# A change to a kernel

A Trainium2 kernel in Tile for eight cores. Each change is traced through the code before it is run; then its result is given, and at the end why.

## The inputs

From the reference program:

~~~python
D_MODEL = 2048
BATCH = 1
SEQ = 512
DEPTH = 1
CHUNK = 64
QBLOCK = 128
FOX_HEADS = 16
FOX_HEAD_DIM = 64
FOX_WIDTH = FOX_HEADS * FOX_HEAD_DIM
MLA_HEADS = 8
MLA_NOPE_DIM = 128
MLA_ROPE_DIM = 64
MLA_V_DIM = 128
MLA_Q_LORA = 512
MLA_KV_LORA = 256
MLA_QK_DIM = MLA_NOPE_DIM + MLA_ROPE_DIM
MLA_WIDTH = MLA_HEADS * MLA_V_DIM
ROPE_THETA = 10000.0
D_FF = 4 * D_MODEL
LN_EPS = 1e-5
RMS_EPS = 1e-6
N_ADA = 6
IN_SPLITS = (3 * FOX_WIDTH, FOX_HEADS, MLA_Q_LORA, MLA_KV_LORA, MLA_ROPE_DIM, D_MODEL, D_MODEL)
D_IN = sum(IN_SPLITS)
kernel_name = 'hybrid_fox_mla_sqrelu_block'
_drawn_inputs = setup_float32
def setup_float32(seed: int = 0) -> dict:
    key = jax.random.key(0)
    ks = jax.random.split(key, 24)
    beta = (8.0 * DEPTH) ** -0.25
    f32 = jnp.float32
    def nrm(k, shape, fan_in, mult=1.0):
        return jax.random.normal(k, shape, f32) * (fan_in ** -0.5) * mult
    def gain(k, shape):
        return 1.0 + 0.02 * jax.random.normal(k, shape, f32)
    def bias(k, shape):
        return 0.02 * jax.random.normal(k, shape, f32)
    return {
        'x': jax.random.normal(ks[0], (BATCH, SEQ, D_MODEL), f32),
        'c': jax.random.normal(ks[1], (BATCH, D_MODEL), f32),
        'w_ada': nrm(ks[2], (DEPTH, D_MODEL, N_ADA * D_MODEL), D_MODEL),
        'b_ada': bias(ks[3], (DEPTH, N_ADA * D_MODEL)),
        'w_in': nrm(ks[4], (DEPTH, D_MODEL, D_IN), D_MODEL),
        'b_forget': jax.random.uniform(ks[5], (DEPTH, FOX_HEADS), f32, minval=1.0, maxval=5.0),
        'g_q_norm': gain(ks[6], (DEPTH, MLA_Q_LORA)),
        'w_q_up': nrm(ks[7], (DEPTH, MLA_Q_LORA, MLA_HEADS * MLA_QK_DIM), MLA_Q_LORA),
        'g_kv_norm': gain(ks[8], (DEPTH, MLA_KV_LORA)),
        'w_kv_up': nrm(ks[9], (DEPTH, MLA_KV_LORA, MLA_HEADS * (MLA_NOPE_DIM + MLA_V_DIM)), MLA_KV_LORA),
        'w_branch_fox': nrm(ks[10], (DEPTH, FOX_WIDTH, D_MODEL), FOX_WIDTH),
        'w_branch_mla': nrm(ks[11], (DEPTH, MLA_WIDTH, D_MODEL), MLA_WIDTH),
        'w_out': nrm(ks[12], (DEPTH, D_MODEL, D_MODEL), D_MODEL, beta),
        'ln1_g': gain(ks[13], (DEPTH, D_MODEL)),
        'ln1_b': bias(ks[14], (DEPTH, D_MODEL)),
        'w_mlp_up': nrm(ks[15], (DEPTH, D_MODEL, D_FF), D_MODEL),
        'w_mlp_down': nrm(ks[16], (DEPTH, D_FF, D_MODEL), D_FF, beta),
        'ln2_g': gain(ks[17], (DEPTH, D_MODEL)),
        'ln2_b': bias(ks[18], (DEPTH, D_MODEL)),
    }
def setup_float32(seed=0):
    import zlib
    import numpy as np
    out = dict(_drawn_inputs(seed))
    spreads = {}
    factors = {'g_q_norm': 8.0,
     'w_q_up': 3.512,
     'g_kv_norm': 8.0,
     'ln1_g': 2.758,
     'ln1_b': 2.81,
     'ln2_g': 2.83,
     'ln2_b': 2.843}
    for name, (base, spread) in spreads.items():
        noise = np.random.default_rng([zlib.crc32(name.encode()), seed]).standard_normal(out[name].shape)
        drawn = base * np.exp(spread * noise) if base else spread * noise
        out[name] = __import__('jax').numpy.asarray(drawn.astype(out[name].dtype))
    for name, factor in factors.items():
        out[name] = (out[name] * factor).astype(out[name].dtype)
    return out
def setup_inputs():
    return {k: jnp.asarray(v).astype(jnp.bfloat16) for k, v in setup_float32(0).items()}
~~~

## The kernel

This version passes the check below.

~~~python
import math
import numpy as np
import ml_dtypes
from concourse import bass, mybir
F32 = mybir.dt.float32
BF = mybir.dt.bfloat16
ACT = mybir.ActivationFunctionType
ALU = mybir.AluOpType
AX = mybir.AxisListType
GROUPS = [list(range(8))]
ALL = ("core_a", "core_b", "hbm")
P = 128
D = 2048
S = 512
ALPHA = 2.0 ** 0.25
LN_EPS = 1e-5
RMS_EPS = 1e-6
CW = 106
MLA_SCALE = 192.0 ** -0.5
def input_shard_spec():
    return {
        "x": (None, None, ALL),
        "w_q_up": (None, None, ALL),
        "w_kv_up": (None, None, ALL),
        "w_branch_fox": (None, None, ALL),
        "w_branch_mla": (None, None, ALL),
        "w_out": (None, None, ALL),
        "w_mlp_up": (None, None, ALL),
        "w_mlp_down": (None, ALL, None),
        "ln1_g": (None, ALL),
        "ln1_b": (None, ALL),
        "ln2_g": (None, ALL),
        "ln2_b": (None, ALL),
    }
def _const_tables():
    bf = ml_dtypes.bfloat16
    ident = np.eye(P, dtype=np.float32)
    q = np.arange(P)[:, None]
    k = np.arange(P)[None, :]
    mask_f = np.where(k <= q, 0.0, -1e30)
    mask_m = np.where(k // 64 <= q // 64, 0.0, -1e30)
    g = CW * np.arange(8)[:, None] + np.arange(P)[None, :]
    valid = np.arange(P)[None, :] < CW
    isq = ((g >= 16) & (g < 528) & valid).astype(np.float32)
    iskv = ((g >= 528) & (g < 784) & valid).astype(np.float32)
    mats = [ident, mask_f, mask_m]
    sel = np.zeros((P, P), np.float32)
    rot = np.zeros((P, P), np.float32)
    for i in range(64):
        p = 528 + 256 + i - 7 * CW
        for h in (0, 64):
            sel[p, h + i] = 1.0
            if i >= 32:
                rot[p, h + i - 32] = -1.0
            else:
                rot[p, h + i + 32] = 1.0
    mats += [sel, rot]
    pos = np.arange(S, dtype=np.float32)
    inv = (10000.0 ** (-np.arange(0, 64, 2, dtype=np.float32) / 64)).astype(np.float32)
    ang = inv[:, None] * pos[None, :]
    cos = np.concatenate([np.cos(ang)] * 2, 0)
    sin = np.concatenate([np.sin(ang)] * 2, 0)
    tabs = np.stack([np.concatenate([cos, cos], 0), np.concatenate([sin, sin], 0), np.concatenate([cos, sin], 0)], 1)
    return (
        np.ascontiguousarray(np.stack(mats, 1)).astype(bf),
        np.ascontiguousarray(tabs).astype(bf),
        np.eye(16, dtype=np.float32),
        np.ascontiguousarray(np.stack([isq.T, iskv.T], 2)[:CW]).astype(bf),
        np.ones((8 * CW,), bf),
    )
def kernel(tc, ins, outs):
    nc = tc.nc
    mats_np, tabs_np, eye16_np, own_np, one_np = _const_tables()
    mats_d = nc.inline_tensor(mats_np, name="mats")
    tabs_d = nc.inline_tensor(tabs_np, name="tabs")
    eye_d = nc.inline_tensor(eye16_np, name="eye16")
    own_d = nc.inline_tensor(own_np, name="own")
    one_d = nc.inline_tensor(one_np, name="onevec")
    gcat = nc.dram_tensor("gcat", [8 * CW], BF)
    out = outs[0]
    with tc.sbuf_pool(name="main", bufs=1) as MP, tc.psum_pool(name="ps", bufs=1) as PS:
        def ring(shape, dtype, name):
            return MP.tile(shape, dtype, name=name, tag="w", bufs=20)
        def vring(shape, dtype, name):
            return MP.tile(shape, dtype, name=name, tag="v", bufs=7)
        def gbuf(name):
            return MP.tile([P, 8, 512], BF, name=name, tag="g8", bufs=4)
        def t(shape, dtype, name, bufs=1, tag=None):
            return MP.tile(shape, dtype, name=name, tag=tag or name, bufs=bufs)
        def f2(shape, dtype, name):
            return MP.tile(shape, dtype, name=name, tag="f2", bufs=8)
        def psA(shape, dtype=F32, name="psa"):
            return PS.tile(shape, dtype, name=name, tag="A", bufs=4)
        def psS(shape, dtype=F32, name="pss"):
            return PS.tile(shape, dtype, name=name, tag="S", bufs=2)
        def psT(shape, dtype=BF, name="pst"):
            return PS.tile(shape, dtype, name=name, tag="T", bufs=2)
        def exchange(dst, src, stream=None, **kw):
            with tc.collective(replica_groups=GROUPS, shared_outs=[dst], sems=1, stream=stream) as cc:
                (recv,) = cc.sems
                inc = cc.remote_dma_broadcast_einops(dst, src, remote_sem=recv, **kw)
                cc.wait_inc(recv, inc, acquire=[dst])
        mm = nc.tensor.matmul
        V = nc.vector
        A = nc.scalar
        GP = nc.gpsimd
        EN = mybir.EngineType
        A.preload_act_table_set("natural_log_exp_and_others")
        pid = nc.sync.partition_id()
        paced = []
        def wload(dst, src, eng=None):
            d = (eng or nc.sync).dma_start(out=dst, in_=src)
            depth = 4 if len(paced) < 5 else 3 if len(paced) < 12 else 2
            if len(paced) >= depth:
                tc.add_manual_dep(d.ins, paced[-depth].ins.name,
                                  mybir.DependencyInfo(mybir.DependencyClass.Sync, mybir.DependencyReason.DATA), reason="paced load")
            paced.append(d)
            return d
        def load_ada(v):
            tiles = []
            src = ins["w_ada"][0, :, bass.ds(pid * 256 + v * D, 256)].rearrange("(p k) c -> p k c", k=16)
            for h in range(2):
                a = ring([P, 8, 256], BF, f"ada{v}_{h}")
                wload(a[:], src[:, 8 * h:8 * h + 8, :])
                tiles.append(a)
            return tiles
        held = {}
        def load_win(col, width, name):
            wt = ring([P, 16, width], BF, name)
            held[name] = wload(wt[:], ins["w_in"][0, :, bass.ds(col, width)].rearrange("(k p) c -> p k c", p=P))
            return wt
        ada = {}
        ms_region = tc.manual_schedule(engines={EN.SP, EN.PE, EN.DVE, EN.Activation})
        ms_region.__enter__()
        mats = t([P, 5, P], BF, "mats_sb")
        A.dma_start(out=mats[:, 0:1, :], in_=mats_d[:, 0:1, :])
        ident = mats[:, 0, :]
        xo = t([P, 4, 256], BF, "xo")
        A.dma_start(out=xo[:], in_=ins["x"][0].rearrange("(b p) d -> p b d", p=P))
        cT = t([P, 16], BF, "cT")
        A.dma_start(out=cT[:], in_=ins["c"][0, :].rearrange("(p k) -> p k", p=P))
        rows = t([8, 256], BF, "rows")
        GP.dma_start(out=gcat[0:16], in_=one_d[0:16])
        GP.dma_start(out=gcat[784:848], in_=one_d[784:848])
        GP.dma_start(out=gcat[16:528], in_=ins["g_q_norm"][0, :])
        GP.dma_start(out=gcat[528:784], in_=ins["g_kv_norm"][0, :])
        ada[1] = load_ada(1)
        nc.sync.dma_start(out=rows[0:6, :], in_=ins["b_ada"][0].rearrange("(v d) -> v d", v=6)[:, bass.ds(pid * 256, 256)])
        nc.sync.dma_start(out=rows[6:7, :], in_=ins["ln1_g"][:, :])
        nc.sync.dma_start(out=rows[7:8, :], in_=ins["ln1_b"][:, :])
        wc = load_win(pid * CW + 3072, CW, "wc")
        ada[0] = load_ada(0)
        held["ada0"] = paced[-2]
        bfor = t([16, 1], BF, "bfor")
        nc.sync.dma_start(out=bfor[:], in_=ins["b_forget"][0, :].unsqueeze(1))
        own = t([CW, 1, 2], BF, "own")
        nc.sync.dma_start(out=own[:], in_=own_d[:, bass.ds(pid, 1), :])
        gown = t([CW, 1], BF, "gown")
        nc.sync.dma_start(out=gown[:], in_=gcat[bass.ds(pid * CW, CW)].unsqueeze(1))
        onehot = t([P, 2], F32, "onehot")
        nc.sync.dma_start(out=onehot[64:80, :], in_=eye_d[:, bass.ds(pid * 2, 2)])
        nc.sync.dma_start(out=onehot[96:112, :], in_=eye_d[:, bass.ds(pid * 2, 2)])
        wk = load_win(pid * P + 1024, P, "wk")
        wq = load_win(pid * P, P, "wq")
        wv = load_win(pid * P + 2048, P, "wv")
        nc.sync.dma_start(out=mats[:, 1:5, :], in_=mats_d[:, 1:5, :])
        ones_bf = t([P, P], BF, "ones_bf")
        V.memset(ones_bf[:], 1.0)
        epsc = t([P, 2], F32, "epsc")
        V.memset(epsc[:, 0:1], LN_EPS)
        V.memset(epsc[:, 1:2], LN_EPS / ALPHA ** 2)
        ones_row = f2([16, S], F32, "ones_row")
        V.memset(ones_row[:], 1.0)
        qa = [t([112, S], BF, f"qa{h}") for h in range(2)]
        ka = [t([112, S], BF, f"ka{h}") for h in range(2)]
        for h in range(2):
            GP.memset(qa[h][64:96, :], 0.0)
            GP.memset(ka[h][64:96, :], 0.0)
        wqu = t([P, 5, 256], BF, "wqu")
        wkv = t([P, 4, 256], BF, "wkv")
        GP.memset(wqu[:, 0, :], 0.0)
        GP.memset(wkv[:, 0, :], 0.0)
        GP.memset(wkv[:, 3, :], 0.0)
        th = t([P, 16], F32, "th")
        A.activation(th[:], cT[:], ACT.Exp, scale=-1.0)
        sc = t([P, 16], F32, "sc")
        V.tensor_scalar(out=sc[:], in0=th[:], scalar1=1e30, scalar2=1.0, op0=ALU.min, op1=ALU.add)
        V.reciprocal(sc[:], sc[:])
        V.tensor_tensor(out=sc[:], in0=sc[:], in1=cT[:], op=ALU.mult)
        scb = t([P, 16, 2], BF, "scb")
        V.tensor_copy(scb[:, :, 0], sc[:])
        V.tensor_tensor(out=scb[:, :, 1], in0=sc[:], in1=scb[:, :, 0], op=ALU.subtract)
        xt = t([P, 2, S], BF, "xt")
        xps = []
        for j in range(2):
            xp = psT([P, S], BF, "xp")
            for b in range(4):
                nc.tensor.transpose(out=xp[:, b * P:(b + 1) * P], in_=xo[:, b, j * P:(j + 1) * P], identity=ident)
            xps.append(xp)
        def mod_cols(vs, name):
            ps = psS([P, len(vs), 2, 2], F32, name + "p")
            for i, v in enumerate(vs):
                for j in range(2):
                    for k in range(16):
                        mm(ps[:, i, j, :], ada[v][k // 8][:, k % 8, j * P:(j + 1) * P], scb[:, k, :], start=k == 0, stop=k == 15)
            sums = t([P, len(vs), 2], F32, name)
            V.tensor_reduce(out=sums[:], in_=ps[:], axis=AX.X, op=ALU.add)
            return sums
        vps = psS([P, 2, 8], BF, "vps")
        for j in range(2):
            nc.tensor.transpose(out=vps[:, j, :], in_=rows[:, j * P:(j + 1) * P], identity=mats[0:8, 0, 0:8])
        vec = t([P, 2, 8], F32, "vec")
        V.tensor_copy(vec[:], vps[:])
        xT = []
        def send_x(j):
            V.tensor_copy(xt[:, j, :], xps[j][:])
            xg = gbuf(f"xT{j}")
            exchange(xg[:], xt[:, j, :], stream=f"h{j}", repeat="R p f -> S p R f")
            xT.append(xg)
        def send_mod(v, name):
            mps = mod_cols((v,), f"mod{v}")
            ms = t([P, 2], F32, f"ms{v}")
            last = V.scalar_tensor_tensor(out=ms[:], in0=mps[:, 0, :], scalar=float(v), in1=vec[:, :, v], op0=ALU.add, op1=ALU.add)
            g = t([P, 8, 2], F32, f"mg{v}")
            exchange(g[:], ms[:], stream="st", repeat="R p f -> S p R f")
            return g, last
        send_x(0)
        mgs, last = send_mod(1, "scale")
        tc.add_manual_dep(held["ada0"].ins, last.ins.name,
                          mybir.DependencyInfo(mybir.DependencyClass.Sync, mybir.DependencyReason.DATA), reason="exchanges first")
        send_x(1)
        gof = t([CW, 1], F32, "gof")
        V.tensor_copy(gof[:], gown[:])
        whi = ring([P, 16, CW], BF, "whi")
        wlo = ring([P, 16, CW], BF, "wlo")
        pc = psA([P, S], name="pc")
        pk = psA([P, S], name="pk")
        pq = psA([P, S], name="pq")
        DTS = [2 * r + j for j in range(2) for r in range(8)]
        def split_w(j, q):
            ds4 = slice(8 * q + j, 8 * q + 8, 2)
            wf = f2([P, 4, CW], F32, "wf")
            V.tensor_tensor(out=wf[:], in0=wc[:, ds4, :], in1=mgs[:, 4 * q:4 * q + 4, j:j + 1].broadcast_to([P, 4, CW]), op=ALU.mult)
            A.copy(whi[:, ds4, :], wf[:])
            V.tensor_tensor(out=wlo[:, ds4, :], in0=wf[:], in1=whi[:, ds4, :], op=ALU.subtract)
        def c_part(j, rs=range(8)):
            for r in rs:
                dt = 2 * r + j
                mm(pc[0:CW, :], whi[:, dt, :], xT[j][:, r, :], start=dt == 0, stop=False)
                mm(pc[0:CW, :], wlo[:, dt, :], xT[j][:, r, :], start=False, stop=dt == 15)
        uT = [vring([P, 4, S], BF, f"uT{j}") for j in range(4)]
        def U(dt):
            return uT[2 * (dt % 2) + dt // 8][:, dt // 2 % 4, :]
        def make_u(j, q):
            for r in range(4 * q, 4 * q + 4):
                dt = 2 * r + j
                s1 = mgs[:, r, j:j + 1]
                s2 = mgh[:, r, j:j + 1]
                if r % 4 < 2:
                    V.tensor_scalar(out=U(dt), in0=xT[j][:, r, :], scalar1=s1, scalar2=s2, op0=ALU.mult, op1=ALU.add)
                else:
                    A.activation(U(dt), xT[j][:, r, :], ACT.Identity, bias=s2, scale=s1)
        def kq_part(w, p, j):
            for r in range(8):
                dt = 2 * r + j
                mm(p[:], w[:, dt, :], U(dt), start=dt == 0, stop=dt == 15)
        wks = [f2([P, 8, P], BF, f"wks{j}") for j in range(2)]
        def scale_wk(j):
            for q in range(2):
                V.tensor_tensor(out=wks[j][:, 4 * q:4 * q + 4, :], in0=wk[:, 8 * q + j:8 * q + 8:2, :],
                                in1=mgs[:, 4 * q:4 * q + 4, j:j + 1].broadcast_to([P, 4, P]), op=ALU.mult)
        def k_part(j):
            for r in range(8):
                mm(pk[:], wks[j][:, r, :], xT[j][:, r, :], start=j + r == 0, stop=j * r == 7)
        def shift_bias(w, n, name):
            bp = psS([P, 2], F32, name + "p")
            for dt in range(16):
                mm(bp[0:n, :], w[:, dt, :], shl[:, dt // 2, dt % 2, :], start=dt == 0, stop=dt == 15)
            b = t([n, 1], F32, name)
            V.tensor_reduce(out=b[:], in_=bp[0:n, :], axis=AX.X, op=ALU.add)
            return b
        split_w(0, 0)
        split_w(0, 1)
        split_w(1, 0)
        split_w(1, 1)
        c_part(0)
        c_part(1, range(0, 4))
        mgh, _ = send_mod(0, "shift")
        c_part(1, range(4, 8))
        scale_wk(0)
        scale_wk(1)
        shl = t([P, 8, 2, 2], BF, "shl")
        V.tensor_copy(shl[:, :, :, 0], mgh[:])
        V.tensor_tensor(out=shl[:, :, :, 1], in0=mgh[:], in1=shl[:, :, :, 0], op=ALU.subtract)
        make_u(0, 0)
        k_part(0)
        cb = shift_bias(wc, CW, "cb")
        cv = f2([CW, S], F32, "cv")
        V.tensor_scalar(out=cv[:], in0=pc[0:CW, :], scalar1=cb[:], scalar2=gof[:], op0=ALU.add, op1=ALU.mult)
        chi = t([CW, S], BF, "cs")
        A.copy(chi[:], cv[:])
        clo = t([CW, S], BF, "rkv")
        V.tensor_tensor(out=clo[:], in0=cv[:], in1=chi[:], op=ALU.subtract)
        csq = f2([CW, S], BF, "csq")
        A.activation(csq[:], pc[0:CW, :], ACT.Square, bias=cb[:])
        cgh = gbuf("cgh")
        cgl = gbuf("cgl")
        exchange(cgh[0:CW], chi[:], stream="h0", repeat="R p f -> S p R f")
        make_u(0, 1)
        rsp = psS([P, 4, 2], F32, "rsp")
        for b in range(4):
            mm(rsp[:, b, :], csq[:, b * P:(b + 1) * P], own[:, 0, :], start=True, stop=True)
        rss = t([P, 8], F32, "rss")
        V.tensor_copy(rss[:], rsp[:].rearrange("p a b -> p (a b)"))
        rsg = t([P, 8, 8], F32, "rsg")
        exchange(rsg[:], rss[:], stream="st", repeat="R p f -> S p R f")
        exchange(cgl[0:CW], clo[:], stream="h1", repeat="R p f -> S p R f")
        k_part(1)
        kb = shift_bias(wk, P, "kb")
        make_u(1, 0)
        make_u(1, 1)
        kq_part(wq, pq, 0)
        kq_part(wq, pq, 1)
        for h in range(2):
            for base in (64, 96):
                GP.tensor_copy(qa[h][base:base + 16, :], onehot[base:base + 16, h:h + 1].broadcast_to([16, S]))
        nc.sync.dma_start(out=wqu[16:CW, 0, 0:192], in_=ins["w_q_up"][0, 0:90, :])
        nc.sync.dma_start(out=wqu[0:CW, 1:4, 0:192], in_=ins["w_q_up"][0, 90:408, :].rearrange("(r p) c -> p r c", p=CW))
        nc.sync.dma_start(out=wqu[0:104, 4, 0:192], in_=ins["w_q_up"][0, 408:512, :])
        nc.sync.dma_start(out=wkv[104:CW, 0, :], in_=ins["w_kv_up"][0, 0:2, :])
        nc.sync.dma_start(out=wkv[0:CW, 1:3, :], in_=ins["w_kv_up"][0, 2:214, :].rearrange("(r p) c -> p r c", p=CW))
        nc.sync.dma_start(out=wkv[0:42, 3, :], in_=ins["w_kv_up"][0, 214:256, :])
        tabs = t([P, 3, S], BF, "tabs_sb")
        nc.sync.dma_start(out=tabs[:], in_=tabs_d[:])
        wg = []
        for s in range(2):
            src = ins["w_in"][0, :, bass.ds(pid * 256 + 3920 + s * D, 256)].rearrange("(k p) c -> p k c", p=P)
            for h in range(2):
                w = ring([P, 8, 256], BF, f"wg{s}_{h}")
                wload(w[:], src[:, 8 * h:8 * h + 8, :])
                wg.append(w)
        bc4 = t([P, 5, 256], BF, "bc4")
        for i, nme in enumerate(("ln1_g", "ln1_b", "ln2_g", "ln2_b")):
            nc.sync.dma_start(out=bc4[:, i, :], in_=ins[nme][0, :].partition_broadcast(P))
        nc.sync.dma_start(out=bc4[:, 4, :], in_=ins["b_ada"][0, bass.ds(pid * 256 + 5 * D, 256)].partition_broadcast(P))
        wbr = []
        for nme in ("w_branch_fox", "w_branch_mla"):
            w = ring([P, 8, 256], BF, nme)
            wload(w[:], ins[nme][0].rearrange("(k p) c -> p k c", p=P))
            wbr.append(w)
        wo = []
        for h in range(2):
            w = ring([P, 8, 256], BF, f"wo{h}")
            wload(w[:], ins["w_out"][0, h * 1024:(h + 1) * 1024, :].rearrange("(k p) c -> p k c", p=P))
            wo.append(w)
        for v in (2, 4, 3, 5):
            ada[v] = load_ada(v)
        w1 = []
        for h in range(8):
            w = ring([P, 2, 1024], BF, f"w1_{h}")
            wload(w[:], ins["w_mlp_up"][0, h * 256:(h + 1) * 256, :].rearrange("(k p) c -> p k c", p=P))
            w1.append(w)
        w2 = []
        for h in range(8):
            w = ring([P, D], BF, f"w2_{h}")
            held[f"w2_{h}"] = wload(w[:], ins["w_mlp_down"][0, h * P:(h + 1) * P, :])
            w2.append(w)
        tg = [vring([P, 4, 256], F32, f"tg{h}") for h in range(2)]
        gps = {}
        def gates_mm(half, s, j, part=None):
            hs = slice(half * 256, half * 256 + 256)
            if j == 0 and not part:
                gps[half, s] = psA([P, 2, 256], name="gp")
            gp = gps[half, s]
            for dt in range(16) if part is None else range(8 * part, 8 * part + 8):
                mm(gp[:, j, :], wg[2 * s + dt // 8][:, dt % 8, j * P:(j + 1) * P], U(dt)[:, hs],
                   start=dt == 0, stop=dt == 15)
        def gates_act(half, s):
            ge = f2([P, 2, 256], F32, "ge")
            A.activation(ge[:], gps[half, s][:], ACT.Exp, scale=-1.0)
            V.tensor_scalar(out=ge[:], in0=ge[:], scalar1=1e18, scalar2=None, op0=ALU.min)
            A.activation(ge[:], ge[:], ACT.Ln, bias=1.0)
            A.activation(tg[half][:, 2 * s:2 * s + 2, :], ge[:], ACT.Exp, scale=-1.0)
        def gates(half, s):
            gates_mm(half, s, 0)
            gates_mm(half, s, 1)
            gates_act(half, s)
        nbf = t([16, 1], F32, "nbf")
        V.tensor_scalar(out=nbf[:], in0=bfor[:], scalar1=-1.0, scalar2=None, op0=ALU.mult)
        fy = f2([16, S], F32, "fy")
        V.tensor_scalar(out=fy[:], in0=cgh[0:16, 0, :], scalar1=-1.0, scalar2=nbf[:], op0=ALU.mult, op1=ALU.add)
        fa = f2([16, S], F32, "fa")
        A.activation(fa[:], fy[:], ACT.Abs)
        A.activation(fa[:], fa[:], ACT.Exp, scale=-1.0)
        A.activation(fa[:], fa[:], ACT.Ln, bias=1.0)
        for h in range(2):
            V.tensor_scalar(out=ka[h][0:64, :], in0=pk[64 * h:64 * h + 64, :], scalar1=kb[64 * h:64 * h + 64, :], scalar2=None, op0=ALU.add)
        for h in range(2):
            A.activation(qa[h][0:64, :], pq[64 * h:64 * h + 64, :], ACT.Copy, scale=0.125)
        pv = psA([P, 4, P], name="pv")
        for b in range(4):
            for dt in range(16):
                mm(pv[:, b, :], U(dt)[:, b * P:(b + 1) * P], wv[:, dt, :], start=dt == 0, stop=dt == 15)
        rtot = t([P, 4, 2], F32, "rtot")
        V.tensor_reduce(out=rtot[:].rearrange("p a b -> p (a b)"), in_=rsg[:].rearrange("p r f -> p f r"), axis=AX.X, op=ALU.add)
        V.tensor_scalar(out=rtot[:, :, 0], in0=rtot[:, :, 0], scalar1=1.0 / (512 * MLA_SCALE ** 2),
                        scalar2=RMS_EPS / MLA_SCALE ** 2, op0=ALU.mult, op1=ALU.add)
        V.tensor_scalar(out=rtot[:, :, 1], in0=rtot[:, :, 1], scalar1=1.0 / 256, scalar2=RMS_EPS, op0=ALU.mult, op1=ALU.add)
        rroot = t([P, 4, 2], F32, "rroot")
        A.activation(rroot[:], rtot[:], ACT.Ln)
        A.activation(rroot[:], rroot[:], ACT.Exp, scale=-0.5)
        rhi = t([P, 4, 2], BF, "rhi")
        V.tensor_copy(rhi[:], rroot[:])
        rlo = t([P, 4, 2], F32, "rlo")
        V.tensor_tensor(out=rlo[:], in0=rroot[:], in1=rhi[:], op=ALU.subtract)
        for n, r0, r1 in ((CW, 0, 4), (104, 4, 5)):
            A.activation(wqu[0:n, r0:r1, 192:224], wqu[0:n, r0:r1, 160:192], ACT.Copy, scale=-1.0)
            A.copy(wqu[0:n, r0:r1, 224:256], wqu[0:n, r0:r1, 128:160])
        V.scalar_tensor_tensor(out=fa[:], in0=fy[:], scalar=0.0, in1=fa[:], op0=ALU.max, op1=ALU.add)
        fc = f2([16, S], F32, "fc")
        V.tensor_tensor_scan(out=fc[:], data0=ones_row[:], data1=fa[:], initial=0.0, op0=ALU.mult, op1=ALU.add)
        gates_mm(0, 0, 0)
        gates_mm(0, 0, 1)
        rbc = {}
        for i in (1, 0):
            rp = psA([P, S], name="rp")
            for e, root in enumerate((rroot, rlo)):
                dgr = f2([P, 4, P], BF, "dgr")
                for b in range(4):
                    V.tensor_scalar(out=dgr[:, b, :], in0=ident, scalar1=root[:, b, i:i + 1], scalar2=None, op0=ALU.mult)
                mm(rp[:], ones_bf[:], dgr[:].rearrange("p a b -> p (a b)"), start=e == 0, stop=e == 1)
            rb = f2([P, S], F32, "rb")
            A.copy(rb[:], rp[:])
            rbc[i] = rb
        rq, rkv = rbc[0], rbc[1]
        vf = t([P, 4, P], BF, "vf")
        V.tensor_copy(vf[:], pv[:])
        fh = t([16, S], BF, "fh")
        V.tensor_copy(fh[:], fc[:])
        for h in range(2):
            V.tensor_copy(ka[h][64:80, :], fh[:])
        fl = t([16, S], BF, "fl")
        V.tensor_tensor(out=fl[:], in0=fc[:], in1=fh[:], op=ALU.subtract)
        for h in range(2):
            V.tensor_copy(ka[h][96:112, :], fl[:])
        tabq = f2([P, S], F32, "tabq")
        V.tensor_tensor(out=tabq[:], in0=rq[:], in1=tabs[:, 2, :], op=ALU.mult)
        gates_act(0, 0)
        def hilo(ps, scale_bc, name):
            full = f2([P, S], F32, name + "f")
            V.tensor_tensor(out=full[:], in0=ps[:], in1=scale_bc[:], op=ALU.mult)
            hi = t([P, S], BF, name)
            A.copy(hi[:], full[:])
            lo = t([P, S], BF, name + "l")
            V.tensor_tensor(out=lo[:], in0=full[:], in1=hi[:], op=ALU.subtract)
            return hi, lo
        pkn = psA([P, S], name="pkn")
        for i, src in enumerate((cgh, cgl)):
            for r in range(4):
                mm(pkn[:], wkv[0:CW, r, 0:P], src[0:CW, 4 + r, :], start=i + r == 0, stop=i * r == 3)
        kn, knl = hilo(pkn, rkv, "kn")
        pqn = psA([P, S], name="pqn")
        for i, src in enumerate((cgh, cgl)):
            for r in range(5):
                n = 104 if r == 4 else CW
                mm(pqn[:], wqu[0:n, r, 0:P], src[0:n, r, :], start=i + r == 0, stop=i * r == 4)
        qn, qnl = hilo(pqn, rq, "qn")
        ybuf = [t([P, 2, 256], BF, f"y{h}") for h in range(2)]
        kr = t([P, S], BF, "kr")
        qr = t([P, S], BF, "qr")
        vm = t([P, 4, P], BF, "vm")
        def fill_kr():
            pra = psA([P, S], name="pra")
            mm(pra[:], mats[0:CW, 3, :], cgh[0:CW, 7, :], start=True, stop=True)
            prb = psA([P, S], name="prb")
            mm(prb[:], mats[0:CW, 4, :], cgh[0:CW, 7, :], start=True, stop=True)
            kr1 = f2([P, S], F32, "kr1")
            kr2 = f2([P, S], F32, "kr2")
            V.tensor_tensor(out=kr1[:], in0=pra[:], in1=tabs[:, 0, :], op=ALU.mult)
            V.tensor_tensor(out=kr2[:], in0=prb[:], in1=tabs[:, 1, :], op=ALU.mult)
            V.tensor_tensor(out=kr[:], in0=kr1[:], in1=kr2[:], op=ALU.add)
        def fill_qr():
            pqr = psA([P, S], name="pqr")
            for r in range(5):
                n = 104 if r == 4 else CW
                mm(pqr[:], wqu[0:n, r, P:256], cgh[0:n, r, :], start=r == 0, stop=r == 4)
            V.tensor_tensor(out=qr[:], in0=pqr[:], in1=tabq[:], op=ALU.mult)
        def fill_vm():
            pvm = psA([P, 4, P], name="pvm")
            for b in range(4):
                for r in range(4):
                    mm(pvm[:, b, :], cgh[0:CW, 4 + r, b * P:(b + 1) * P], wkv[0:CW, r, P:256], start=r == 0, stop=r == 3)
            for b in range(4):
                A.activation(vm[:, b, :], pvm[:, b, :], ACT.Copy, scale=rroot[:, b, 1:2])
        g1h, s2p, gpr, bpr = [t([P, 2], F32, n) for n in ("g1h", "s2p", "gpr", "bpr")]
        def fill_gate1():
            mp2 = mod_cols((2,), "mod1")
            V.tensor_tensor(out=g1h[:], in0=mp2[:, 0, :], in1=vec[:, :, 2], op=ALU.add)
            V.tensor_scalar(out=g1h[:], in0=g1h[:], scalar1=1.0 / ALPHA, scalar2=None, op0=ALU.mult)
        def fill_mod2():
            mp2 = mod_cols((4, 3), "mod2")
            V.scalar_tensor_tensor(out=s2p[:], in0=mp2[:, 0, :], scalar=1.0, in1=vec[:, :, 4], op0=ALU.add, op1=ALU.add)
            V.tensor_tensor(out=gpr[:], in0=vec[:, :, 6], in1=s2p[:], op=ALU.mult)
            V.tensor_tensor(out=bpr[:], in0=vec[:, :, 7], in1=s2p[:], op=ALU.mult)
            V.tensor_tensor(out=bpr[:], in0=bpr[:], in1=vec[:, :, 3], op=ALU.add)
            V.tensor_tensor(out=bpr[:], in0=bpr[:], in1=mp2[:, 1, :], op=ALU.add)
        def att_s(kind, qi):
            w = (qi + 1) * P
            qs = slice(qi * P, qi * P + P)
            sp = psS([P, S], F32, "sp")
            if kind < 2:
                mm(sp[:, 0:w], qa[kind][:, qs], ka[kind][:, 0:w], start=True, stop=False)
                mm(sp[:, w - P:w], ident, mats[:, 1, :], start=False, stop=True)
            else:
                mm(sp[:, 0:w], qn[:, qs], kn[:, 0:w], start=True, stop=False)
                mm(sp[:, 0:w], qn[:, qs], knl[:, 0:w], start=False, stop=False)
                mm(sp[:, 0:w], qnl[:, qs], kn[:, 0:w], start=False, stop=False)
                mm(sp[:, 0:w], qr[:, qs], kr[:, 0:w], start=False, stop=False)
                mm(sp[:, w - P:w], ident, mats[:, 2, :], start=False, stop=True)
            nm = t([P, 1], F32, "nm", bufs=4)
            V.tensor_reduce(out=nm[:], in_=sp[:, 0:w], axis=AX.X, op=ALU.max, negate=True)
            pe = t([P, S], BF, "pe", bufs=4)
            sm = t([P, 1], F32, "sm", bufs=4)
            A.activation(pe[:, 0:w], sp[:, 0:w], ACT.Exp, bias=nm[:], accum_out=sm[:])
            return pe, sm
        def att_n(kind, qi, pe, sm):
            w = (qi + 1) * P
            rs = t([P, 1], F32, "rs", bufs=4)
            V.reciprocal(rs[:], sm[:])
            V.tensor_scalar(out=pe[:, 0:w], in0=pe[:, 0:w], scalar1=rs[:], scalar2=None, op0=ALU.mult)
        def att_t(kind, qi, pe, sm):
            pt = psT([P, 4, P], BF, "pt")
            for kb in range(qi + 1):
                nc.tensor.transpose(out=pt[:, kb, :], in_=pe[:, kb * P:(kb + 1) * P], identity=ident)
            pT = t([P, 4, P], BF, "pT", bufs=4)
            if kind == 2:
                A.copy(pT[:, 0:qi + 1, :], pt[:, 0:qi + 1, :])
            else:
                V.tensor_copy(pT[:, 0:qi + 1, :], pt[:, 0:qi + 1, :])
            return pT
        def att_v(kind, qi, half, pT):
            yp = psA([P, P], name="yp")
            vv = vf if kind < 2 else vm
            for kb in range(qi + 1):
                mm(yp[:], vv[:, kb, :], pT[:, kb, :], start=kb == 0, stop=kb == qi)
            o = slice((qi % 2) * P, (qi % 2) * P + P)
            if kind < 2:
                r = slice(64 * kind, 64 * kind + 64)
                V.tensor_copy(ybuf[half][r, 0, o], yp[r, :])
            else:
                A.copy(ybuf[half][:, 1, o], yp[:])
        mgb = []
        mts = {}
        bps = {}
        yg = []
        def branch_mm(half, s, j):
            if j == 0:
                bps[half, s] = psA([P, 2, 256], name="bp")
            for r in range(8):
                mm(bps[half, s][:, j, :], wbr[s][:, r, j * P:(j + 1) * P], yg[half][:, r, s * 256:s * 256 + 256], start=r == 0, stop=r == 7)
        def branch(half, s, done=False):
            if not done:
                branch_mm(half, s, 0)
                branch_mm(half, s, 1)
            bp = bps[half, s]
            mt = t([P, 2, 256], BF, f"mt{s}", tag="pT", bufs=4)
            V.tensor_tensor(out=mt[:], in0=bp[:], in1=tg[half][:, 2 * s:2 * s + 2, :], op=ALU.mult)
            mts[half, s] = mt
            if s == 1:
                ml = t([P, 2, 256], BF, "ml", tag=f"y{half}")
                V.tensor_tensor(out=ml[:], in0=mts[half, 0][:], in1=mt[:], op=ALU.add)
                g = gbuf(f"mgb{half}")
                mgb.append(g)
                exchange(g[:].rearrange("p r (t f) -> p r t f", t=2), ml[:], stream=f"h{half}", repeat="R p t f -> S p R t f")
        def send_y(half):
            g = gbuf(f"yg{half}")
            yg.append(g)
            exchange(g[:].rearrange("p r (t f) -> p r t f", t=2), ybuf[half][:], stream=f"h{half}",
                     repeat="R p t f -> S p R t f")
        units = [(k, 2 * h + q, h) for h in range(2) for ks in ((0, 1), (2,)) for q in range(2) for k in ks]
        fill_kr()
        fill_qr()
        fill = {0: [lambda: gates_mm(0, 1, 0)], 1: [lambda: (gates_mm(0, 1, 1), gates_act(0, 1))], 2: [fill_vm],
                4: [lambda: gates_mm(1, 0, 0, 0)], 5: [lambda: gates_mm(1, 0, 0, 1)], 6: [fill_gate1],
                8: [lambda: gates_mm(1, 0, 1, 0)], 9: [lambda: (gates_mm(1, 0, 1, 1), gates_act(1, 0))],
                12: [lambda: branch_mm(0, 0, 0)], 13: [lambda: branch_mm(0, 0, 1)]}
        stS, stT = {}, {}
        n = len(units)
        for i in range(n + 3):
            if i < n:
                stS[i] = att_s(*units[i][:2])
            if 1 <= i <= n:
                att_n(*units[i - 1][:2], *stS[i - 1])
            for f in fill.get(i, []):
                f()
            if 2 <= i <= n + 1:
                stT[i - 2] = att_t(*units[i - 2][:2], *stS[i - 2])
            if i >= 3:
                att_v(*units[i - 3], stT[i - 3])
                if i - 3 == n // 2 - 1:
                    send_y(0)
                if i - 3 == n - 1:
                    send_y(1)
        zz = []
        ug = []
        rstd1 = []
        zqs = []
        sg1 = []
        schls = []
        ops = {}
        def wout(half, j):
            if j == 0:
                zz.append(t([P, 2, 256], BF, f"z{half}", tag=f"ka{half}"))
                zqs.append(t([P, 2, 256], BF, "zq", tag=("knl", "qnl")[half]))
            z, zq = zz[half], zqs[half]
            op = psA([P, 256], name="op")
            for k in range(16):
                mm(op[:], wo[k // 8][:, k % 8, j * P:(j + 1) * P], mgb[half][:, k // 2, (k % 2) * 256:(k % 2) * 256 + 256],
                   start=k == 0, stop=k == 15)
            V.scalar_tensor_tensor(out=z[:, j, :], in0=op[:], scalar=g1h[:, j:j + 1], in1=xt[:, j, half * 256:half * 256 + 256],
                                   op0=ALU.mult, op1=ALU.add)
            V.tensor_tensor(out=zq[:, j, :], in0=z[:, j, :], in1=z[:, j, :], op=ALU.mult)
        def ln1_stats(half):
            z, zq = zz[half], zqs[half]
            sp = psS([P, 4], F32, "stp")
            for i, src in enumerate((z, zq)):
                for b in range(2):
                    for j in range(2):
                        mm(sp[:, 2 * i + b:2 * i + b + 1], src[:, j, b * P:(b + 1) * P], ones_bf[:, 0:1], start=j == 0, stop=j == 1)
            st = t([P, 4], F32, "st", bufs=2)
            V.tensor_copy(st[:], sp[:])
            sg = t([P, 8, 4], F32, "sg", bufs=2)
            exchange(sg[:], st[:], stream="st", repeat="R p f -> S p R f")
            sg1.append(sg)
        def ln1_scale(half):
            sg = sg1[half]
            tot = t([P, 4], F32, "tot", bufs=2)
            V.tensor_reduce(out=tot[:], in_=sg[:].rearrange("p r f -> p f r"), axis=AX.X, op=ALU.add)
            m2 = t([P, 2], F32, "m2", bufs=2)
            V.tensor_tensor(out=m2[:], in0=tot[:, 0:2], in1=tot[:, 0:2], op=ALU.mult)
            V.scalar_tensor_tensor(out=m2[:], in0=m2[:], scalar=-1.0 / D, in1=tot[:, 2:4], op0=ALU.mult, op1=ALU.add)
            sc4 = t([P, 4], F32, f"sc4{half}")
            A.activation(m2[:], m2[:], ACT.Ln, bias=epsc[:, 1:2], scale=1.0 / D)
            A.activation(sc4[:, 0:2], m2[:], ACT.Exp, scale=-0.5)
            V.scalar_tensor_tensor(out=sc4[:, 2:4], in0=tot[:, 0:2], scalar=-1.0 / D, in1=sc4[:, 0:2], op0=ALU.mult, op1=ALU.mult)
            rstd1.append(sc4)
            shi = t([P, 4], BF, "shi", bufs=2)
            V.tensor_copy(shi[:], sc4[:])
            slo = t([P, 4], F32, f"slo{half}")
            V.tensor_tensor(out=slo[:], in0=sc4[:], in1=shi[:], op=ALU.subtract)
            dgs = []
            for src in (sc4, slo):
                dg = f2([P, 4, P], BF, "dg")
                for i in range(4):
                    V.tensor_scalar(out=dg[:, i, :], in0=ident, scalar1=src[:, i:i + 1], scalar2=None, op0=ALU.mult)
                dgs.append(dg)
            schls.append(dgs)
        def ln1_bc(half):
            z, schl = zz[half], schls[half]
            bp = psS([P, 4, P], F32, "bcp")
            for e, dg in enumerate(schl):
                mm(bp[:].rearrange("p a b -> p (a b)"), ones_bf[:], dg[:].rearrange("p a b -> p (a b)"), start=e == 0, stop=e == 1)
            t1 = f2([P, 2, 256], F32, "t1")
            rb = bp[:, 0:2, :].rearrange("p a b -> p (a b)").unsqueeze(1).broadcast_to([P, 2, 256])
            nb = bp[:, 2:4, :].rearrange("p a b -> p (a b)").unsqueeze(1).broadcast_to([P, 2, 256])
            V.tensor_tensor(out=t1[:], in0=z[:], in1=rb, op=ALU.mult)
            V.tensor_tensor(out=t1[:], in0=t1[:], in1=nb, op=ALU.add)
            u2 = t([P, 2, 256], BF, "u2", tag=f"qa{half}")
            for j in range(2):
                last = A.activation(u2[:, j, :], t1[:, j, :], ACT.Identity, bias=bpr[:, j:j + 1], scale=gpr[:, j:j + 1])
            if half == 0:
                tc.add_manual_dep(held["w2_0"].ins, last.ins.name,
                                  mybir.DependencyInfo(mybir.DependencyClass.Sync, mybir.DependencyReason.DATA), reason="exchanges first")
            g = gbuf(f"ug{half}")
            ug.append(g)
            exchange(g[:].rearrange("p r (t f) -> p r t f", t=2), u2[:], stream=f"h{half}", repeat="R p t f -> S p R t f")
        hT = [vring([P, 8, 256], BF, f"hT{h}") for h in range(2)]
        def up(half, hts):
            for ht in hts:
                hp = psA([P, 256], name="hp")
                for k in range(16):
                    mm(hp[:], w1[k // 2][:, k % 2, ht * P:(ht + 1) * P], ug[half][:, k // 2, (k % 2) * 256:(k % 2) * 256 + 256],
                       start=k == 0, stop=k == 15)
                rl = t([P, 256], BF, "rl", bufs=3)
                A.activation(rl[:], hp[:], ACT.Relu)
                V.tensor_tensor(out=hT[half][:, ht, :], in0=rl[:], in1=rl[:], op=ALU.mult)
        g2 = t([P, 256], F32, "g2")
        def gate2():
            g2p = psS([P, 256], F32, "g2p")
            for k in range(16):
                mm(g2p[:], scb[:, k, 0:1].broadcast_to([P, P]), ada[5][k // 8][:, k % 8, :], start=k == 0, stop=k == 15)
            V.tensor_tensor(out=g2[:], in0=g2p[:], in1=bc4[:, 4, :], op=ALU.add)
        x1 = []
        def residual(half):
            for b in (2 * half, 2 * half + 1):
                x = t([P, 256], F32, "x1", tag="pe", bufs=4)
                zt = psT([P, 2, P], BF, "zt")
                for j in range(2):
                    nc.tensor.transpose(out=zt[:, j, :], in_=zz[half][:, j, (b % 2) * P:(b % 2) * P + P], identity=ident)
                s4 = rstd1[half]
                V.tensor_scalar(out=x[:], in0=zt[:].rearrange("p a b -> p (a b)"), scalar1=s4[:, b % 2:b % 2 + 1],
                                scalar2=s4[:, 2 + b % 2:3 + b % 2], op0=ALU.mult, op1=ALU.add)
                V.scalar_tensor_tensor(out=x[:], in0=x[:], scalar=ALPHA, in1=bc4[:, 0, :], op0=ALU.mult, op1=ALU.mult)
                V.scalar_tensor_tensor(out=x[:], in0=bc4[:, 1, :], scalar=ALPHA, in1=x[:], op0=ALU.mult, op1=ALU.add)
                x1.append(x)
        parts, rvs, rr, sts, sgs, outs_d, sqs = {}, {}, {}, {}, {}, {}, {}
        def down_mm(b, pieces, half_cols, ch):
            half = b // 2
            ts = slice((b % 2) * P, (b % 2) * P + P)
            w = 256 // pieces
            per = 512 // w
            key = (b, half_cols)
            if ch == 0:
                parts[key] = (vring if pieces == 1 else f2)([P, 8, w], BF, f"part{b}_{half_cols}")
            dp = psA([P, per, w], name="dp")
            for ht in range(8):
                rhs = w2[ht][:].rearrange("p (r c) -> p r c", r=8)[:, per * ch:per * ch + per, half_cols * w:half_cols * w + w]
                mm(dp[:], hT[half][:, ht, ts], rhs, start=ht == 0, stop=ht == 7)
            dst = parts[key][:, per * ch:per * ch + per, :]
            last = ch == 8 // per - 1
            if not last:
                A.copy(dst, dp[:])
            else:
                h = per // 2
                A.copy(dst[:, 0:h], dp[:, 0:h])
                V.tensor_copy(dst[:, h:per], dp[:, h:per])
                rvs[key] = (ring if pieces == 1 else f2)([P, 8, w], BF, f"rv{b}_{half_cols}")
                exchange(rvs[key][:], parts[key][:], stream=f"d{b % 2}", rearrange="R p S f -> S p R f")
        def ln2_sum(b, pieces, i):
            w = 256 // pieces
            cs = slice(i * w, i * w + w)
            if i == 0:
                sts[b] = t([P, 2, pieces], F32, f"st2_{pieces}", bufs=2)
                rr[b] = t([P, 256], F32, "r", tag=("cs", "rkv")[b % 2])
            rv, st, r = rvs[b, i], sts[b], rr[b]
            if b == 3:
                ap = psS([P, w], F32, "ap")
                for k in range(8):
                    mm(ap[:], ident, rv[:, k, :], start=k == 0, stop=k == 7)
            else:
                for h in (4, 2):
                    V.tensor_tensor(out=rv[:, 0:h, :], in0=rv[:, 0:h, :], in1=rv[:, h:2 * h, :], op=ALU.add)
                ap = t([P, w], F32, "ap", tag="pT", bufs=4)
                V.tensor_tensor(out=ap[:], in0=rv[:, 0, :], in1=rv[:, 1, :], op=ALU.add)
            a3 = t([P, 256], F32, "a3", tag=("vf", "vm")[b % 2])
            V.tensor_tensor(out=a3[:, cs], in0=ap[:], in1=g2[:, cs], op=ALU.mult)
            V.scalar_tensor_tensor(out=r[:, cs], in0=a3[:, cs], scalar=1.0, in1=x1[b][:, cs], op0=ALU.mult, op1=ALU.add,
                                   accum_out=st[:, 0, i:i + 1])
            rq2 = t([P, 256], F32, "rq2", tag="pT", bufs=4)
            sqs[b] = A.activation(rq2[:, cs], r[:, cs], ACT.Square, accum_out=st[:, 1, i:i + 1])
        def ln2_send(b, pieces):
            sg = t([P, 8, 2, pieces], F32, f"sg2_{pieces}", bufs=2)
            exchange(sg[:], sts[b][:], stream="st", repeat="R p f i -> S p R f i")
            sgs[b] = sg
        def ln2_out(b, pieces):
            r, sg = rr[b], sgs[b]
            tot = t([P, 2], F32, "tot2", bufs=2)
            V.tensor_reduce(out=tot[:], in_=sg[:].rearrange("p r f i -> p f r i"), axis=AX.XY, op=ALU.add)
            m2 = t([P, 1], F32, "m22", bufs=2)
            V.tensor_tensor(out=m2[:], in0=tot[:, 0:1], in1=tot[:, 0:1], op=ALU.mult)
            V.scalar_tensor_tensor(out=m2[:], in0=m2[:], scalar=-1.0 / D, in1=tot[:, 1:2], op0=ALU.mult, op1=ALU.add)
            rs = t([P, 1], F32, "rs2", bufs=2)
            A.activation(m2[:], m2[:], ACT.Ln, bias=epsc[:, 0:1], scale=1.0 / D)
            A.activation(rs[:], m2[:], ACT.Exp, scale=-0.5)
            V.tensor_scalar(out=tot[:, 0:1], in0=tot[:, 0:1], scalar1=1.0 / D, scalar2=None, op0=ALU.mult)
            V.scalar_tensor_tensor(out=r[:], in0=r[:], scalar=tot[:, 0:1], in1=bc4[:, 2, :], op0=ALU.subtract, op1=ALU.mult)
            ob = t([P, 256], BF, "ob", bufs=2)
            V.scalar_tensor_tensor(out=ob[:], in0=r[:], scalar=rs[:], in1=bc4[:, 3, :], op0=ALU.mult, op1=ALU.add)
            og = ring([P, 8, 256], BF, f"og{b}")
            exchange(og[:], ob[:], stream=f"h{b % 2}", repeat="R p f -> S p R f")
            outs_d[b] = nc.sync.dma_start(out=out[0, b * P:(b + 1) * P, :], in_=og[:].rearrange("p r f -> p (r f)"))
        branch(0, 0, True)
        branch(0, 1)
        gates(1, 1)
        branch(1, 0)
        wout(0, 0)
        wout(0, 1)
        branch_mm(1, 1, 0)
        ln1_stats(0)
        branch_mm(1, 1, 1)
        branch(1, 1, True)
        gate2()
        ln1_scale(0)
        fill_mod2()
        ln1_bc(0)
        wout(1, 0)
        wout(1, 1)
        up(0, (0,))
        ln1_stats(1)
        up(0, (1,))
        ln1_scale(1)
        up(0, (2, 3))
        ln1_bc(1)
        up(0, (4, 5, 6, 7))
        residual(0)
        up(1, (0, 1, 2, 3))
        residual(1)
        up(1, (4, 5, 6, 7))
        for b in range(4):
            down_mm(b, 1, 0, 0)
            down_mm(b, 1, 0, 1)
            if b:
                ln2_sum(b - 1, 1, 0)
                ln2_send(b - 1, 1)
            down_mm(b, 1, 0, 2)
            down_mm(b, 1, 0, 3)
            if b:
                ln2_out(b - 1, 1)
        ln2_sum(3, 1, 0)
        ln2_send(3, 1)
        ln2_out(3, 1)
        tc.add_manual_dep(outs_d[2].ins, sqs[3].ins.name,
                          mybir.DependencyInfo(mybir.DependencyClass.Sync, mybir.DependencyReason.DATA), reason="moments first")
        ms_region.__exit__(None, None, None)
~~~

## The check

Each version is built for the chip and then run in the instruction-level simulator with its race detector on. The run must end, and the outputs must be finite and agree with the reference within bounds. A version can fail by a data race, a semaphore race, a deadlock, NaN or inf, wrong values, a read of memory that it has not written, or a refusal by the build. The simulator fills memory that was never written with NaN and refuses most reads of bytes that still belong to an earlier tile. Tile gives a tile its slot at its first write; tiles of one tag take their slots in the order in which the code first writes them, while other ready work may be reordered; a deadlock over slots is found when the kernel is built.

## Change 1, to the kernel above

~~~diff
--- before.py
+++ after.py
@@ -149,8 +149,6 @@
         nc.sync.dma_start(out=rows[6:7, :], in_=ins["ln1_g"][:, :])
         nc.sync.dma_start(out=rows[7:8, :], in_=ins["ln1_b"][:, :])
         wc = load_win(pid * CW + 3072, CW, "wc")
-        ada[0] = load_ada(0)
-        held["ada0"] = paced[-2]
         bfor = t([16, 1], BF, "bfor")
         nc.sync.dma_start(out=bfor[:], in_=ins["b_forget"][0, :].unsqueeze(1))
         own = t([CW, 1, 2], BF, "own")
@@ -160,6 +158,10 @@
         onehot = t([P, 2], F32, "onehot")
         nc.sync.dma_start(out=onehot[64:80, :], in_=eye_d[:, bass.ds(pid * 2, 2)])
         nc.sync.dma_start(out=onehot[96:112, :], in_=eye_d[:, bass.ds(pid * 2, 2)])
+        ada[0] = load_ada(0)
+        held["ada0"] = paced[-2]
+        whi = vring([P, 16, CW], BF, "whi")
+        wlo = vring([P, 16, CW], BF, "wlo")
         wk = load_win(pid * P + 1024, P, "wk")
         wq = load_win(pid * P, P, "wq")
         wv = load_win(pid * P + 2048, P, "wv")
@@ -206,11 +208,6 @@
             sums = t([P, len(vs), 2], F32, name)
             V.tensor_reduce(out=sums[:], in_=ps[:], axis=AX.X, op=ALU.add)
             return sums
-        vps = psS([P, 2, 8], BF, "vps")
-        for j in range(2):
-            nc.tensor.transpose(out=vps[:, j, :], in_=rows[:, j * P:(j + 1) * P], identity=mats[0:8, 0, 0:8])
-        vec = t([P, 2, 8], F32, "vec")
-        V.tensor_copy(vec[:], vps[:])
         xT = []
         def send_x(j):
             V.tensor_copy(xt[:, j, :], xps[j][:])
@@ -225,24 +222,19 @@
             exchange(g[:], ms[:], stream="st", repeat="R p f -> S p R f")
             return g, last
         send_x(0)
+        vps = psS([P, 2, 8], BF, "vps")
+        for j in range(2):
+            nc.tensor.transpose(out=vps[:, j, :], in_=rows[:, j * P:(j + 1) * P], identity=mats[0:8, 0, 0:8])
+        vec = t([P, 2, 8], F32, "vec")
+        V.tensor_copy(vec[:], vps[:])
         mgs, last = send_mod(1, "scale")
         tc.add_manual_dep(held["ada0"].ins, last.ins.name,
                           mybir.DependencyInfo(mybir.DependencyClass.Sync, mybir.DependencyReason.DATA), reason="exchanges first")
         send_x(1)
-        gof = t([CW, 1], F32, "gof")
-        V.tensor_copy(gof[:], gown[:])
-        whi = ring([P, 16, CW], BF, "whi")
-        wlo = ring([P, 16, CW], BF, "wlo")
         pc = psA([P, S], name="pc")
         pk = psA([P, S], name="pk")
         pq = psA([P, S], name="pq")
         DTS = [2 * r + j for j in range(2) for r in range(8)]
-        def split_w(j, q):
-            ds4 = slice(8 * q + j, 8 * q + 8, 2)
-            wf = f2([P, 4, CW], F32, "wf")
-            V.tensor_tensor(out=wf[:], in0=wc[:, ds4, :], in1=mgs[:, 4 * q:4 * q + 4, j:j + 1].broadcast_to([P, 4, CW]), op=ALU.mult)
-            A.copy(whi[:, ds4, :], wf[:])
-            V.tensor_tensor(out=wlo[:, ds4, :], in0=wf[:], in1=whi[:, ds4, :], op=ALU.subtract)
         def c_part(j, rs=range(8)):
             for r in rs:
                 dt = 2 * r + j
@@ -269,8 +261,8 @@
             for q in range(2):
                 V.tensor_tensor(out=wks[j][:, 4 * q:4 * q + 4, :], in0=wk[:, 8 * q + j:8 * q + 8:2, :],
                                 in1=mgs[:, 4 * q:4 * q + 4, j:j + 1].broadcast_to([P, 4, P]), op=ALU.mult)
-        def k_part(j):
-            for r in range(8):
+        def k_part(j, rs=range(8)):
+            for r in rs:
                 mm(pk[:], wks[j][:, r, :], xT[j][:, r, :], start=j + r == 0, stop=j * r == 7)
         def shift_bias(w, n, name):
             bp = psS([P, 2], F32, name + "p")
@@ -279,22 +271,36 @@
             b = t([n, 1], F32, name)
             V.tensor_reduce(out=b[:], in_=bp[0:n, :], axis=AX.X, op=ALU.add)
             return b
-        split_w(0, 0)
-        split_w(0, 1)
-        split_w(1, 0)
-        split_w(1, 1)
+        wfs = []
+        for j in range(2):
+            for q in range(2):
+                ds4 = slice(8 * q + j, 8 * q + 8, 2)
+                wf = f2([P, 4, CW], F32, "wf")
+                V.tensor_tensor(out=wf[:], in0=wc[:, ds4, :], in1=mgs[:, 4 * q:4 * q + 4, j:j + 1].broadcast_to([P, 4, CW]), op=ALU.mult)
+                A.copy(whi[:, ds4, :], wf[:])
+                wfs.append((ds4, wf))
+                if len(wfs) > 1:
+                    ds4, wf = wfs[-2]
+                    V.tensor_tensor(out=wlo[:, ds4, :], in0=wf[:], in1=whi[:, ds4, :], op=ALU.subtract)
+        ds4, wf = wfs[-1]
+        V.tensor_tensor(out=wlo[:, ds4, :], in0=wf[:], in1=whi[:, ds4, :], op=ALU.subtract)
+        gof = t([CW, 1], F32, "gof")
+        V.tensor_copy(gof[:], gown[:])
         c_part(0)
         c_part(1, range(0, 4))
-        mgh, _ = send_mod(0, "shift")
+        mgh, last = send_mod(0, "shift")
+        tc.add_manual_dep(held["wq"].ins, last.ins.name,
+                          mybir.DependencyInfo(mybir.DependencyClass.Sync, mybir.DependencyReason.DATA), reason="exchanges first")
         c_part(1, range(4, 8))
         scale_wk(0)
-        scale_wk(1)
         shl = t([P, 8, 2, 2], BF, "shl")
         V.tensor_copy(shl[:, :, :, 0], mgh[:])
         V.tensor_tensor(out=shl[:, :, :, 1], in0=mgh[:], in1=shl[:, :, :, 0], op=ALU.subtract)
+        k_part(0, range(0, 4))
+        cb = shift_bias(wc, CW, "cb")
+        k_part(0, range(4, 8))
+        scale_wk(1)
         make_u(0, 0)
-        k_part(0)
-        cb = shift_bias(wc, CW, "cb")
         cv = f2([CW, S], F32, "cv")
         V.tensor_scalar(out=cv[:], in0=pc[0:CW, :], scalar1=cb[:], scalar2=gof[:], op0=ALU.add, op1=ALU.mult)
         chi = t([CW, S], BF, "cs")
~~~

### Trace

**1. The diff, hunk by hunk.**
- `load_ada(0)` and `held["ada0"]` move below the `onehot` loads. `whi` and `wlo` are now made there by `vring` (tag "v", 7 slots) instead of `ring` (tag "w", 20 slots).
- - `vps` (PSUM tag "S") and `vec` leave their old place.
- They return between `send_x(0)` and `send_mod(1)`. `gof` and the old `whi`/`wlo` lines leave, and `split_w` is removed.
- `k_part` gains a range `rs`.
- The split is now inline, with the `wlo` subtraction one trip late, and `gof` follows it. The load of `wq` gains a manual dependency on the last Vector instruction of `send_mod(0)`. `k_part(0)` is cut in two around `cb`, and `scale_wk(1)` and `make_u(0, 0)` move later.

**2. Load order.** Does moving `ada[0]` change what `paced[-2]` names? The paced loads run `ada1_0, ada1_1, wc, ada0_0, ada0_1, wk, wq, wv`, since the lines moved across use plain `dma_start`. After `load_ada(0)`, `paced[-2]` is `ada0_0`, as before. `held["wq"]` is set by `held[name] = wload(...)` with name "wq", and holds an object with `.ins`.

`ada0` now stands behind `gown` on the SP queue. `gown` reads `gcat`, written by four GpSimd DMAs at the head of that engine's work, which need only inputs and `one_d`. Nothing there waits for `ada0`.

**3. The new hold on `wq`.** Does `send_mod(0)` need anything that waits behind `wq`? Its `last` reads `mod_cols((0,))`, which reads `ada0` and `scb`, and reads `vec`, which comes from `rows`. On the PE it stands behind `c_part(0)` and `c_part(1, range(0, 4))`, which read `whi`, `wlo`, `xT[0]` and `xT[1]`. On Vector it stands behind the split (`wc`, `mgs`) and `gof` (`gown`). On SP, `rows`, `wc`, `gown` and `ada0` all stand before `wq`.

Behind `wq` are `wv`, `mats[:, 1:5]`, `wqu`, `wkv`, `tabs` and the later weights. The transposes so far use `mats[:, 0:1]`, loaded from the Scalar queue. `scale_wk(0)`, the first reader of `wk`, stands after `mod0`, and `wk` precedes `wq` anyway.

**4. Could the exchanges sit behind `wq` on SP?** `xT` and `mgs` come through `exchange`, traced after the `wq` load. The printed kernel holds `w2_0` for the end of `ln1_bc(0)`, which needs the `yg` and `mgb` exchanges traced after the `w2_0` load. It passes, so a blocked SP load does not hold back later exchanges. A peer's hold is likewise met by exchanges that need no later SP load.

**5. Slot order of tag "w".** First writes within a tag follow code order, so a `whi` placed after `wq` in tag "w" would wait for `wq`, while `wq` waits for `mod0` and `mod0` for `whi`. The new lines `whi = vring(...)` and `wlo = vring(...)` take both out of that tag. After `wq`, tag "w" holds `wv`, `wg`, `wbr` and later weights, none read before `mod0`.

The tag's count now runs: 8 tiles through `wv`, 16 through `wo`, 20 through `ada4`. The 21st, `ada3_0`, can take `ada1_0`'s slot, free after `mod1`. `ada5` can take `wc` and `ada0_0`. `w1_7` is the 32nd and faces the 12th, the last `wg`, read last by `gates(1, 1)`, which precedes `up`. `w2_0` is the 33rd and faces the first `wbr`, last read by `branch_mm(1, 0, ...)`, ahead of the down projection. No reader of an old slot depends on its new tenant.

**6. Tag "v".** A slot is 4096 bytes: `uT` is 4·512·2, and `whi` is 16·106·2 = 3392, so the tag does not grow. First writes run `whi, wlo, uT0..uT3, tg0`, filling 7 slots. `make_u(0,0)` touches dt 0, 2, 4, 6, all in `uT0`, so that order holds.

`tg1` is the eighth, written in `gates_act(1, 0)`. It needs `whi` released, whose last reader is `c_part(1, range(4, 8))`, long before on the PE. `hT0` gets `wlo`'s slot. `hT1` and the `part` tiles follow the release of `uT` after `gates(1, 1)` and of `tg` after the branches. No cycle forms.

**7. The split.** Trip 1: (j, q) = (0, 0), `ds4` = 0, 2, 4, 6, `mgs` ranks 0 to 3; multiply and copy only. Trip 2: (0, 1), `ds4` = 8..14, then the subtraction for trip 1. Trip 4: (1, 1), `ds4` = 9, 11, 13, 15, then the subtraction for trip 3; after the loop, the fourth. `ds4` and `wf` are rebound inside the `if`, but each trip sets both anew. All 16 planes of `whi` and `wlo` are written once, by the same arithmetic, before `c_part`.

Four `wf` plus `ones_row` make 5 of 8 "f2" slots. `wks0`, `wks1` and `cv` make 8. `csq` takes the slot of `wf0`, released by a finished subtraction.

**8. PSUM order.** Tag "S" still goes `vps, mod1p, mod0p, cbp, rsp, kbp`. `mod1p` reuses nothing; `mod0p` takes `vps`'s slot after the `vec` copy, which Vector issues before `mod1`'s reduction. `vec` is written before its reader `send_mod(1)`.

`pk` begins at j = r = 0 with `start`, and `stop` falls at j·r = 7. The cut at r = 4 puts `cbp` matmuls between, in another tile and therefore another bank, so the `start` there clears no bits of `pk`. The Trainium skill's PSUM page limits that clear to the bank written.

**9. The new order after `mod0`.** Vector runs `scale_wk(0)`, two `shl` writes, the `cb` reduction, `scale_wk(1)`, `make_u`, `cv`. The PE runs the first `k_part(0)` half (needs `wks0`), `cbp` (needs `shl` and `wc`), the second half, then `rsp` after `csq`. Does the `cb` reduction hold up anything `cbp` needs? `wks0` and `shl` precede it on Vector, so no. `gof` and `cb` exist before `cv`. `k_part(1)` still follows `scale_wk(1)`.

**10. Weighing.** No operand changes engine or memory in an illegal way, and no arithmetic changes. The riskiest addition is the `wq` hold, which could close a slot cycle; `whi = vring([P, 16, CW], BF, "whi")` and its `wlo` twin prevent it. The forecast is a pass, the residual doubt being the builder's handling of the new backward dependency.

Verdict before the run: it passes the check (chance of passing: 91 in 100).

### Result

The version passed the check.

## Why change 1 passed

A near version deadlocked:

~~~text
concourse.bass_interp.DeadlockException: Deadlock detected!
Core 0, ins I-141, InstDMACopy from kernel.py::112 deadlocked waiting for instruction I-336, InstTensorScalarPtr from kernel.py::218 to complete in instruction I-141
Core 0, ins I-143, InstDMACopy from kernel.py::112 deadlocked waiting for instruction I-141, InstDMACopy from kernel.py::112 to start in instruction I-143
Core 0, ins I-144, InstDMACopy from kernel.py::166 deadlocked waiting for instruction I-143, InstDMACopy from kernel.py::112 to start in instruction I-144
Core 0, ins I-260, InstTensorCopy from kernel.py::280 deadlocked waiting for instruction I-143, InstDMACopy from kernel.py::112 to start in instruction I-260
[cut]
~~~

From that version to this one:

~~~diff
--- before.py
+++ after.py
@@ -161,4 +161,6 @@
         ada[0] = load_ada(0)
         held["ada0"] = paced[-2]
+        whi = vring([P, 16, CW], BF, "whi")
+        wlo = vring([P, 16, CW], BF, "wlo")
         wk = load_win(pid * P + 1024, P, "wk")
         wq = load_win(pid * P, P, "wq")
@@ -230,6 +232,4 @@
                           mybir.DependencyInfo(mybir.DependencyClass.Sync, mybir.DependencyReason.DATA), reason="exchanges first")
         send_x(1)
-        whi = ring([P, 16, CW], BF, "whi")
-        wlo = ring([P, 16, CW], BF, "wlo")
         pc = psA([P, S], name="pc")
         pk = psA([P, S], name="pk")
~~~

The tightest place is the new hold: `held["wq"]` waits for `last` of `send_mod(0)`. On the PE, whose order the `manual_schedule` region fixes, that step's matmuls follow `c_part(0)`, which reads `whi` and `wlo`.

In the near version both were `ring` tiles, tag "w". Tiles of one tag are first written in code order, so the first `A.copy(whi...)` must follow the loads of `wk`, `wq` and `wv`.

The message shows the cycle. I-141 waits for I-336 to complete, an InstTensorScalarPtr that fits the `scalar_tensor_tensor` of `send_mod(0)`. I-143 waits for I-141 to start, and I-260, an InstTensorCopy, waits for I-143 to start. It prints no tile names, and line 112 is the `dma_start` shared by all calls of `wload`. Counting lines puts 218 at that `scalar_tensor_tensor`, 280 at the `whi` copy and 166 at the load of `mats[:, 1:5]`. I-141, which waits for line 218, is then the held `wq`, and I-143, just ahead of the `mats` load I-144, is `wv`. I-336 in turn needs `c_part`, hence `whi`; that last link comes from the code.

Here `whi = vring([P, 16, CW], BF, "whi")` and its `wlo` twin put both tiles in tag "v", which holds no load. They open it, before `uT`, so no copy waits for `wv`. The tag-order rule is stated with the check.

The kernel before the change had the `ring` tiles after `wv` too, but no hold on `wq`, so those loads could start without `mod0`.

On a chip. No chip run of this version is shown, and a pass in the simulator leaves that open.

The trace in hindsight. Step 5 decided it: a `whi` in tag "w" would wait for `wq`, `wq` for `mod0`, and `mod0` for `whi`. The message reaches `wq` through `wv`, the last load before `whi`; that is the same cycle.

Recounted: 8 tag "w" tiles through `wv`, 20 through `ada4`, `w1_7` the 32nd, `w2_0` the 33rd; 3392 of 4096 bytes; seven "v" tiles through `tg0`; eight "f2" slots through `cv`.

Step 4 rested on inference from the passing kernel's `w2_0` hold, since the code beneath `exchange` (`tc.collective` and its broadcast) is not printed. The pass settles that and step 10's doubt about the backward dependency, in the simulator.

To carry over. When a load is newly held for a later compute result, list the tiles of its tag first written after it: if the held-for result needs one of them, the build's slot order closes a cycle; moving that tile to another tag, as here, is one cure.
